# A change to a kernel

A Trainium2 kernel in Tile. Each change is traced through the code before it is run; then its result is given, and at the end why.

## The inputs

From the reference program:

~~~python
D_MODEL = 1024
BATCH = 1
SEQ = 512
DEPTH = 2
N_MIXERS = 2
N_HEADS = 16
HEAD_DIM = D_MODEL // N_HEADS
Q_BLOCK = 128
CONV_WIDTH = 3
D_FF = 4 * D_MODEL
PLE_DIM = 256
N_ATTN = (DEPTH + 1) // 2
N_CONV = DEPTH // 2
RMS_EPS = 1e-6
NEG_INF = -1e30
kernel_name = "fox_shortconv_hybrid_trunk"
_drawn_inputs = setup_inputs
def setup_inputs(seed: int = 0) -> dict:
    key = jax.random.key(seed)
    ks = jax.random.split(key, 14)
    f32 = jnp.float32
    nrm = lambda k, shape, scale: jax.random.normal(k, shape, f32) * scale
    x = jax.random.normal(ks[0], (BATCH, SEQ, D_MODEL), f32)
    p = jax.random.normal(ks[1], (DEPTH, BATCH, SEQ, PLE_DIM), f32)
    norm_g = 1.0 + nrm(ks[2], (DEPTH, 6, D_MODEL), 0.05)
    w_attn_in = nrm(ks[3], (N_ATTN, D_MODEL, 3 * D_MODEL + N_HEADS), D_MODEL ** -0.5)
    b_forget = 2.0 + nrm(ks[4], (N_ATTN, N_HEADS), 0.5)
    w_attn_out = nrm(ks[5], (N_ATTN, D_MODEL, D_MODEL), D_MODEL ** -0.5)
    w_conv_in = nrm(ks[6], (N_CONV, D_MODEL, 3 * D_MODEL), D_MODEL ** -0.5)
    conv_w = nrm(ks[7], (N_CONV, CONV_WIDTH, D_MODEL), CONV_WIDTH ** -0.5)
    w_conv_out = nrm(ks[8], (N_CONV, D_MODEL, D_MODEL), D_MODEL ** -0.5)
    w_mlp_up = nrm(ks[9], (DEPTH, D_MODEL, D_FF), D_MODEL ** -0.5)
    w_mlp_down = nrm(ks[10], (DEPTH, D_FF, D_MODEL), D_FF ** -0.5)
    w_ple_proj = nrm(ks[11], (DEPTH, PLE_DIM, D_MODEL), PLE_DIM ** -0.5)
    w_ple_gate = nrm(ks[12], (DEPTH, D_MODEL, D_MODEL), D_MODEL ** -0.5)
    return {"x": x, "p": p, "norm_g": norm_g, "w_attn_in": w_attn_in,
            "b_forget": b_forget, "w_attn_out": w_attn_out, "w_conv_in": w_conv_in,
            "conv_w": conv_w, "w_conv_out": w_conv_out, "w_mlp_up": w_mlp_up,
            "w_mlp_down": w_mlp_down, "w_ple_proj": w_ple_proj, "w_ple_gate": w_ple_gate}
def setup_inputs(seed=0):
    import zlib
    import numpy as np
    out = dict(_drawn_inputs(seed))
    spreads = {}
    factors = {}
    for name, (base, spread) in spreads.items():
        noise = np.random.default_rng([zlib.crc32(name.encode()), seed]).standard_normal(out[name].shape)
        drawn = base * np.exp(spread * noise) if base else spread * noise
        out[name] = __import__('jax').numpy.asarray(drawn.astype(out[name].dtype))
    for name, factor in factors.items():
        out[name] = (out[name] * factor).astype(out[name].dtype)
    return out
~~~

## The kernel

This version passes the check below. Parts that the changes do not touch are left out, as marked.

~~~python
from contextlib import ExitStack
import concourse.bass as bass
import concourse.tile as tile
from concourse import mybir
from concourse._compat import with_exitstack
from concourse.masks import make_identity
F32 = mybir.dt.float32
F32R = mybir.dt.float32r
AF = mybir.ActivationFunctionType
ALU = mybir.AluOpType
PSUM = bass.MemoryType.PSUM
DRAM = bass.MemoryType.DRAM
P = 128
D = 1024
S = 512
H = 16
HD = 64
FF = 4096
KT = D // P
NB = S // P
EPS = 1e-6
NEG = -1e30
PUT_OFF = 46000
LAG = 2
AHEAD = 2
PAGES = 70
RAWS = 14
LEAD = 1
V_CHUNKS = ((0, 512), (768, 272), (512, 256))
SOON = 8
O_SOON = 1
FEW = 4
BLOCKS = ((0, 0), (1, 0), (0, 1), (1, 1), (2, 1), (3, 1), (2, 0), (3, 0))
EARLY = 4
TURNED = 2
BY_HAND = 2
LEFT = 10
LATE = 0
PRODUCTS = {
    1: ("A11", "B11"), 2: ("A12", "B21"), 3: ("S4", "B22"), 4: ("A22", "T4"),
    5: ("S1", "T1"), 6: ("S2", "T2"), 7: ("S3", "T3"),
}
STEPS = (1, 2, 4, 5, 6, 7, 3)
SEVENS = "cb"
QUARTERS = ("A11", "A12", "S2", "S1", "S3", "S4", "A22")
ON_POOL = ('S3', 'S4')
class Pair:
    def __init__(self, hi, lo):
        self.hi, self.lo = hi, lo
    def at(self, view):
        return Pair(view(self.hi), view(self.lo))
@with_exitstack
def trunk(ctx: ExitStack, tc, x, pT, g, gT, wv, wqk, bf, wo, wci, wcq, cw, wco, wup, wdn, wpp, wpg, out):
    nc = tc.nc
    pool = lambda name, bufs, **k: ctx.enter_context(tc.tile_pool(name=name, bufs=bufs, **k))
# ... lines 56 to 62 left out
    def page(name, dtype=F32):
        return pages.tile([P, S], dtype, tag="pg", name=name)
    def bank(name):
        return psum.tile([P, S], F32, tag="ps", name=name)
    def stat(name, n=1, dtype=F32):
        return small.tile([P, n], dtype, tag=f"st{n}", name=name, bufs=32 if n == 1 else 8)
    ident = consts.tile([P, P], F32, tag="ident", name="ident")
    make_identity(nc, ident)
    junk = consts.tile([P, S], F32, tag="junk", name="junk")
    neg_half = consts.tile([P, 1], F32, tag="neg_half", name="neg_half")
    nc.gpsimd.memset(neg_half, -0.5)
    loads, order, where, ready, fetched, begun = [], [], {}, {}, [], [0]
    derived, recipes = {}, {}
    last_norm = []
    def plan(key, src):
        where[key] = len(order)
        order.append((key, len(loads)))
        loads.append(src)
    def plan_sums(key, forms, quarters, sums):
        at = {}
        for name, src in quarters:
            at[name] = len(loads)
            loads.append(src)
        for name in forms:
            where[(*key, *name)] = len(order)
            order.append(((*key, *name), at.get(name, key)))
        recipes[key] = at, sums
    def plan_down(l, gr):
        plan_sums(
# ... lines 92 to 94 left out
                ((name, p), wdn[l, c, 4 * gr + 2 * p + r])
                for name, r, c in (("B11", 0, 0), ("B21", 1, 0), ("B12", 0, 1), ("B22", 1, 1))
                for p in range(2)
            ],
            [
                ((name, p), (a, p), (b, p), ALU.subtract)
                for p in range(2)
                for name, a, b in (("T1", "B12", "B11"), ("T3", "B22", "B12"),
                                   ("T2", "B22", "T1"), ("T4", "B21", "T2"))
            ],
        )
    def plan_sevens(key, srcs):
        plan_sums(
            key,
            [(f,) for f in QUARTERS],
            [((name,), src) for name, src in zip(("A11", "A12", "A21", "A22"), srcs)],
            [
                ((name,), (a,), (b,), op)
                for name, a, b, op in (
                    ("S1", "A21", "A22", ALU.add), ("S2", "S1", "A11", ALU.subtract),
                    ("S3", "A11", "A21", ALU.subtract), ("S4", "A12", "S2", ALU.subtract),
                )
            ],
        )
    def fetch(upto):
        while len(fetched) < min(upto, len(loads)):
            n = len(fetched)
            raw = raws.tile([P, S], F32, tag="raw", name=f"raw{n}")
            fetched.append(raw)
            src = loads[n]
            nc.sync.dma_start(raw[:, : src.shape[-1]], src)
    def derive(key):
        at, sums = recipes.pop(key)
        fetch(max(at.values()) + 1)
        B = {name: fetched[n][:, :S] for name, n in at.items()}
        for name, a, b, op in sums:
            t = page("_".join(str(u) for u in (*key, *name)))
            derived[(*key, *name)] = t
            B[name] = t[:, :S]
            ins = nc.gpsimd.tensor_tensor(out=B[name], in0=B[a], in1=B[b], op=op)
            if last_norm:
                tc.add_manual_dep(
                    ins.ins, last_norm.pop().ins.name,
                    mybir.DependencyInfo(mybir.DependencyClass.Sync, mybir.DependencyReason.DATA),
                )
    def prepare(upto, lows=None):
        while begun[0] < min(upto, len(order)):
            n = begun[0]
            begun[0] += 1
            key, at = order[n]
            for of in (key[:3], key[:2]):
                if of in recipes:
                    derive(of)
            hi, lo = page(f"wh{n}", F32R), page(f"wl{n}", F32R)
            if isinstance(at, tuple):
                raw, w = derived.pop(key), S
                eng = nc.gpsimd if (key[0] == "dn" and key[2] > 0) or key[-1] in ON_POOL else nc.vector
            else:
                fetch(at + 1)
                raw, eng, w = fetched[at], lows or nc.vector, loads[at].shape[-1]
                fetched[at] = None
            split(hi[:, :w], lo[:, :w], raw[:, :w], eng)
            ready[key] = Pair(hi[:, :w], lo[:, :w])
    def wide(*key, soon=SOON):
        prepare(where[key] + 1 + soon)
        return ready[key]
    def narrow(*key, k, c, soon=SOON):
        c += k % 2 * 256
        return wide(*key, k // 2, soon=soon).at(lambda u: u[:, c : c + P])
    for l in range(2):
        if l == 0:
            for c, (_, width) in enumerate(V_CHUNKS):
                for k in range(KT * width // 512 if width < 272 else KT):
                    plan(("v", c, k), wv[c][k])
            for i in range(KT):
                for j in range(4):
                    plan(("qk", i, j), wqk[i, j])
            for k in range(KT):
                for n in range(2):
                    plan(("o", n, k), wo[n, k])
        else:
            for s, key in enumerate((("cu", 0), ("b", 0), ("cu", 1))):
                for j in range(4):
                    plan((*key, j), wci[s, j])
            for i in range(2, KT, 2):
                for name in "ucb":
                    s = "cub".index(name)
                    if name in SEVENS:
                        plan_sevens((name, i), [wcq[i // 2 - 1, s, j] for j in range(4)])
                    else:
                        for j in range(4):
                            plan((name, i, j), wcq[i // 2 - 1, s, j])
            for n in range(2):
                for k in range(KT):
                    plan(("co", n, k), wco[n, k])
        for gr in range(8):
            for i in range(2):
                for j in range(4):
                    plan(("up", l, 2 * gr + i, j), wup[l, 2 * gr + i, j])
            if gr < 7:
                plan_down(l, gr)
                continue
            for n in range(2):
                for f in range(4):
                    plan(("dn", l, gr, n, f), wdn[l, n, 4 * gr + f])
        for k in range(2):
            plan(("p", l, k), pT[l, :, k, :])
# ... lines 202 to 208 left out
    def put_off(key, work, columns=PUT_OFF):
        later.append((streamed[0] + columns, key, work))
    def due():
        while later and later[0][0] <= streamed[0]:
            later.pop(0)[2]()
    def need(*keys):
        while any(k in keys for _, k, _ in later):
            later.pop(0)[2]()
    def mm3(ps, a, b, start, stop):
        nc.tensor.matmul(ps, a.hi, b.hi, start=start, stop=False)
        nc.tensor.matmul(ps, a.lo, b.hi, start=False, stop=False)
        nc.tensor.matmul(ps, a.hi, b.lo, start=False, stop=stop)
        streamed[0] += 3 * ps.shape[-1]
        due()
    def split(hi, lo, src, eng=nc.vector):
        nc.scalar.copy(hi, src)
        return eng.tensor_tensor(out=lo, in0=src, in1=hi.bitcast(F32), op=ALU.subtract)
    def gain(l, i):
        ts = [page(f"g{l}_{i}_{n}") for n in range(2)]
        for n in range(2):
            nc.sync.dma_start(
                ts[n][:, :S],
                g[6 * l + i : 6 * l + i + 1, n * S : (n + 1) * S].partition_broadcast(P),
            )
        return ts
    def rstd(parts, name):
        v, y = stat(f"{name}_v"), stat(f"{name}_y")
        nc.gpsimd.tensor_scalar(
            out=v, in0=parts[0], scalar1=parts[1], scalar2=EPS, op0=ALU.add, op1=ALU.add
        )
        nc.gpsimd.tensor_tensor(out=y, in0=v, in1=neg_half, op=ALU.pow)
        return y
    def squares(src, name):
        ss = stat(name)
        nc.scalar.activation(junk, src, AF.Square, scale=D**-0.5, accum_out=ss)
        return ss
    def products(src, name):
        ss = stat(name)
        nc.vector.tensor_tensor_reduce(
            out=page(f"{name}_sq")[:, :S], in0=src, in1=src, scale=1.0 / D, scalar=EPS,
            op0=ALU.mult, op1=ALU.add, accum_out=ss,
        )
        return ss
    def stats(t, xs, name):
        return rstd([squares(xs[n][:, :S], f"{name}_q{n}_{t}") for n in range(2)], f"{name}_r{t}")
    def scaled(t, n, xs, r, gB, name):
        h = page(f"{name}_h{t}_{n}")
        last_norm[:] = [nc.vector.scalar_tensor_tensor(
            out=h[:, :S], in0=xs[n][:, :S], scalar=r, in1=gB[n][:, :S],
            op0=ALU.mult, op1=ALU.mult,
        )]
        return h
    def turned(t, n, h, name):
        ps = bank(f"{name}_p{t}_{n}")
        for j in range(4):
            nc.tensor.transpose(ps[:, j * P : (j + 1) * P], h[:, j * P : (j + 1) * P], ident)
        return ps
    def keep(t, n, ps, hT):
        to = lambda h: h[:, 4 * n : 4 * n + 4, t * P : (t + 1) * P]
        split(to(hT.hi), to(hT.lo), ps.rearrange("p (j c) -> p j c", j=4))
    def pre_norm(t, xs, gB, hT, name, also=lambda t, n, ps: None):
        r = stats(t, xs, name)
        hs = [scaled(t, n, xs, r, gB, name) for n in range(2)]
        def turn():
            for n in range(2):
                ps = turned(t, n, hs[n], name)
                keep(t, n, ps, hT)
                also(t, n, ps)
        put_off(t, turn)
    turned_x = Pair(
        *(normed.tile([P, KT, S], F32R, tag=f"hT{s}", name=f"hT{s}") for s in "hl")
    )
    def gained(m, gB, n, name, out=None):
        mg = page(name) if out is None else out
        nc.vector.tensor_tensor(out=mg[:, :S], in0=m, in1=gB[n][:, :S], op=ALU.mult)
        return mg
    def residual(t, mg, sums, xs, name):
        r = rstd(sums, f"{name}_r{t}")
        for n in range(2):
            nc.vector.scalar_tensor_tensor(
                out=xs[n][:, :S], in0=mg[n][:, :S], scalar=r, in1=xs[n][:, :S],
                op0=ALU.mult, op1=ALU.add,
            )
    def load_x(name, t):
        xs = [page(f"{name}{t}_{n}") for n in range(2)]
        for n in range(2):
            eng = nc.scalar if name == "xa" and n else nc.sync
            eng.dma_start(xs[n][:, :S], x[t * P : (t + 1) * P, n * S : (n + 1) * S])
        return xs
    def tokens_of(pair, t):
        return pair.at(lambda h: h[:, t * P : (t + 1) * P])
    def tokens(pair, k, t):
        return pair.at(lambda h: h[:, k, t * P : (t + 1) * P])
    def soon(t, n):
        return FEW if n else SOON
    def mixer_out(kind, lhs, xs, gB, then, opened):
        mgs, sums = {}, {}
        for t, n in BLOCKS:
            if (t, n) == (2, 0):
                prepare(where[kind, 1, KT - 1] + 1 + SOON)
            at = (t, n) in opened
            ps = opened.pop((t, n)) if at else bank(f"{kind}{n}_{t}")
            for k in range(KT - 1 if at else 0, KT):
                mm3(ps, lhs(k, t), wide(kind, n, k, soon=soon(t, n)), k == 0, k == KT - 1)
            sums[t, n] = squares(ps, f"{kind}s{n}_{t}")
            mgs[t, n] = gained(ps, gB, n, f"{kind}m{n}_{t}")
            if (t, 1 - n) in mgs:
                residual(t, *([d.pop((t, i)) for i in range(2)] for d in (mgs, sums)), xs[t],
                         f"{kind}r")
                then(t)
    def attention(hT, first_x, g_col, by_hand):
        vs = [[page(f"v{t}_{i}", F32R) for i in range(4)] for t in range(NB)]
        n_f = NB * H
        logit = stat("logit", n_f)
        lf = Pair(stat("lf_h", n_f, F32R), stat("lf_l", n_f, F32R))
        neg_c = dram.tile([NB, H, S], F32, tag="neg_c", name="neg_c")
        def logs():
            e, u, lg = stat("f_e", n_f), stat("f_u", n_f), stat("f_l", n_f)
            neg = stat("f_n", n_f)
            nc.vector.tensor_scalar(out=neg, in0=logit, scalar1=-1.0, scalar2=None, op0=ALU.mult)
            nc.vector.tensor_tensor(out=neg, in0=logit, in1=neg, op=ALU.min)
            nc.scalar.activation(e, neg, AF.Exp)
            nc.vector.tensor_scalar(out=u, in0=e, scalar1=1.0, scalar2=None, op0=ALU.add)
            nc.scalar.activation(lg, u, AF.Ln)
            rest, ru = stat("f_r", n_f), stat("f_ru", n_f)
            nc.vector.scalar_tensor_tensor(
                out=rest, in0=u, scalar=-1.0, in1=e, op0=ALU.add, op1=ALU.subtract
            )
            nc.vector.reciprocal(ru, u)
            nc.vector.tensor_tensor(out=rest, in0=rest, in1=ru, op=ALU.mult)
            nc.vector.tensor_tensor(out=lg, in0=lg, in1=rest, op=ALU.subtract)
            logf = stat("logf", n_f)
            nc.vector.scalar_tensor_tensor(
                out=logf, in0=logit, scalar=0.0, in1=lg, op0=ALU.min, op1=ALU.subtract
            )
            split(lf.hi, lf.lo, logf)
        def sums_of_logs(tri):
            ps_c = bank("ps_c")
            for b in range(NB):
                for half in (lf.hi, lf.lo):
                    nc.tensor.matmul(
                        ps_c[:H, b * P :], half[:, b * H : (b + 1) * H], tri[:, : S - b * P],
                        start=b == 0 and half is lf.hi, stop=b == NB - 1 and half is lf.lo,
                    )
            c_T = page("c_T")
            nc.vector.tensor_copy(c_T[:H, :S], ps_c[:H, :])
            for b in range(NB):
                n = (b + 1) * P
                t = page(f"neg_c{b}")
                nc.vector.tensor_scalar(
                    out=t[:H, :n], in0=c_T[:H, :n], scalar1=c_T[:H, b * P : b * P + 1],
                    scalar2=-1.0, op0=ALU.subtract, op1=ALU.mult,
                )
                nc.sync.dma_start(neg_c[b, :, :n], t[:H, :n])
        def values(c, t, ps=None):
            c0, width = V_CHUNKS[c]
            n_v = min(width, D - c0)
            done = ps is not None
            ps = ps if done else bank(f"v{c}_{t}")
            for k in () if done else range(KT):
                if width == 256:
                    w = wide("v", c, k // 2).at(lambda u: u[:, k % 2 * 256 : k % 2 * 256 + 256])
                else:
                    w = wide("v", c, k)
                mm3(ps[:, :width], tokens(hT, k, t), w, k == 0, k == KT - 1)
            def keep_v():
                if n_v < width:
                    nc.vector.tensor_tensor(
                        out=logit[:, t * H : (t + 1) * H], in0=ps[:, n_v:width], in1=b_f,
                        op=ALU.add,
                    )
                for c1 in range(0, n_v, 256):
                    src = ps[:, c1 : c1 + 256].rearrange("p (i e d) -> p i e d", e=2, d=HD)
                    block = vs[t][(c0 + c1) // 256].rearrange("p (i r) -> p i r", i=2)
                    for e in range(2):
                        hi = block[:, :, 192 * e : 192 * e + HD]
                        lo = block[:, :, 64 + 64 * e : 128 + 64 * e]
                        split(hi, lo, src[:, :, e, :])
            return keep_v
        stacked, probs, outs, both = {}, {}, {}, {}
        def project(i):
            heads = [[page(f"{n}{i}_{e}", F32R) for n in ("qs", "kh", "kl")] for e in range(2)]
            stacked[i] = heads
            for s in (1, 0):
# ... lines 393 to 400 left out
                for e in range(2):
                    a, b = slice(64 * e, 64 * e + 64), slice(64 - 64 * e, 128 - 64 * e)
                    q, kh, kl = heads[e]
                    if s == 0:
                        nc.scalar.mul(q[a, :S], ps[a, :], HD**-0.5)
                        nc.vector.scalar_tensor_tensor(
                            out=q[b, :S], in0=ps[a, :], scalar=HD**-0.5,
                            in1=q[a, :S].bitcast(F32), op0=ALU.mult, op1=ALU.subtract,
                        )
                    else:
                        split(kh[a, :S], kl[a, :S], ps[a, :])
                        for h in (kh, kl):
                            nc.sync.dma_start(h[b, :S].bitcast(F32), h[a, :S].bitcast(F32))
                yield
        def bias(h):
# ... lines 416 to 422 left out
            for b, pr in enumerate(probs[h]):
                n = (b + 1) * P
                nc.sync.dma_start(pr, neg_c[b, h : h + 1, :n].partition_broadcast(P))
                nc.gpsimd.affine_select(
                    out=pr[:, b * P : n], in_=pr[:, b * P : n], compare_op=ALU.is_ge,
                    fill=NEG, base=0, pattern=[[-1, P]], channel_multiplier=1,
                )
        def scores(h, b):
# ... lines 431 to 434 left out
            qb = q[:, b * P : n]
            nc.tensor.matmul(ps[:, :n], qb, kh[:, :n], start=True, stop=False)
            nc.tensor.matmul(ps[:, :n], qb, kl[:, :n], start=False, stop=True)
            nmx, sm, rs = (stat(f"{s}{h}_{b}") for s in ("nmx", "sm", "rs"))
            nc.vector.tensor_tensor_reduce(
                out=pr, in0=ps[:, :n], in1=pr, scale=-1.0, scalar=3e38, op0=ALU.add,
# ... lines 441 to 443 left out
            nc.vector.reciprocal(rs, sm)
            nc.gpsimd.tensor_scalar(out=pr, in0=pr, scalar1=rs, scalar2=None, op0=ALU.mult)
        weights, mixed = {}, {}
        def turn(h, j):
            ps = bank(f"pT{h}_{j}")
            for b in range(j, NB):
                nc.tensor.transpose(
                    ps[:, b * P : (b + 1) * P], probs[h][b][:, j * P : (j + 1) * P], ident
                )
            ph, pl = page(f"ph{h}_{j}", F32R), page(f"pl{h}_{j}", F32R)
            split(ph[:, j * P : S], pl[:, j * P : S], ps[:, j * P :])
            weights[h, j] = (ph, pl)
        def mix(h, j):
# ... lines 457 to 463 left out
            v = vs[j][h // 4][:, h % 4 * P : (h % 4 + 1) * P]
            ph, pl = weights.pop((h, j))
            nc.tensor.matmul(ps_o[:, q0:], v, ph[:, q0:S], start=j == 0, stop=False)
            nc.tensor.matmul(ps_o[:, q0:], v, pl[:, q0:S], start=False, stop=j == NB - 1)
            if j == NB - 1:
                a, b = slice(64 * e, 64 * e + 64), slice(64 - 64 * e, 128 - 64 * e)
                o2 = page(f"o2{h}")
                nc.scalar.copy(o2[a, :S], ps_o[b, :])
                nc.vector.tensor_tensor(
                    out=outs[h // 2][a, :S], in0=ps_o[a, :], in1=o2[a, :S], op=ALU.add
                )
                if e == 1:
                    complete.append(h // 2)
                    split_o()
        banks_o = {}
        oT, complete, streaming = [], [], [True]
        def split_o():
            if streaming:
                return
            if not oT:
                oT.append(turned_x)
            while complete:
                k = complete.pop(0)
                split(oT[0].hi[:, k, :], oT[0].lo[:, k, :], outs.pop(k)[:, :S])
        def out_part(ts, ks):
            streaming.clear()
            split_o()
            for k in ks:
                for t in ts:
                    for n in range(2):
                        if (t, n) not in banks_o:
                            banks_o[t, n] = bank(f"o{n}_{t}")
                        w = wide("o", n, k, soon=O_SOON)
                        mm3(banks_o[t, n], tokens(oT[0], k, t), w, k == 0, False)
                        yield
        def stream():
            for i in range(1, KT):
                yield from project(i)
            yield from out_part((0,), range(6))
            yield from out_part((1,), range(6))
            prepare(where["o", 1, KT - 1] + 1)
            yield from out_part((0, 1), (6,))
        name, E = "n0", mybir.EngineType
        turns, banks_v = {}, [bank(f"v0_{t}") for t in range(2)]
        def mean_squares(t):
            half = lambda n: first_x[t][n][:, :S]
            return squares(half(0), f"{name}_q0_{t}"), products(half(1), f"{name}_q1_{t}")
        def scale_rows(t, q):
            r = stat(f"{name}_r{t}")
            v = stat(f"{name}_v{t}")
            nc.vector.tensor_tensor(out=v, in0=q[0], in1=q[1], op=ALU.add)
            nc.gpsimd.tensor_tensor(out=r, in0=v, in1=neg_half, op=ALU.pow)
            hs = []
            for n in range(2):
                hs.append(page(f"{name}_h{t}_{n}"))
                nc.vector.tensor_scalar(
                    out=hs[n][:, :S], in0=first_x[t][n][:, :S], scalar1=r, scalar2=None,
                    op0=ALU.mult,
                )
            return hs
        def turn_rows(t, hs):
            for n in range(2):
                turns[t, n] = turned(t, n, hs[n], name)
        def keep_rows(t, n):
            ps = turns.pop((t, n))
            for j in range(4):
                k = 4 * n + j
                src, h = ps[:, j * P : (j + 1) * P], tokens(hT, k, t)
                nc.scalar.mul(h.hi, src, g_col[:, k : k + 1])
                nc.vector.scalar_tensor_tensor(
                    out=h.lo, in0=src, scalar=g_col[:, k : k + 1], in1=h.hi.bitcast(F32),
                    op0=ALU.mult, op1=ALU.subtract,
                )
        def part(t, k, p, of, start=False, stop=False):
            nc.tensor.matmul(
                banks_v[t], getattr(tokens(hT, k, t), p), getattr(ready["v", 0, k], of),
                start=start, stop=stop,
            )
        def parts(t, ks, stop=False):
            for p, of in (("hi", "hi"), ("lo", "hi"), ("hi", "lo")):
                for k in ks:
                    part(t, k, p, of, start=k == 0 and p == of, stop=stop and k == ks[-1] and of == "lo")
        with tc.manual_schedule(engines={E.PE, E.DVE, E.Activation, E.Pool}):
            work(12)
            q = mean_squares(0)
            hs = scale_rows(0, q)
            prepare(3, nc.gpsimd)
            turn_rows(0, hs)
            keep_rows(0, 0)
            prepare(4, nc.gpsimd)
            q = mean_squares(1)
            for k in range(3):
                part(0, k, "hi", "hi", start=k == 0)
            for k in range(3):
                part(0, k, "lo", "hi")
            part(0, 3, "hi", "hi")
            part(0, 3, "lo", "hi")
            for k in range(3):
                part(0, k, "hi", "lo")
            hs = scale_rows(1, q)
            turn_rows(1, hs)
            part(0, 3, "hi", "lo")
            keep_rows(1, 0)
            keep_rows(0, 1)
            prepare(KT - 1, nc.gpsimd)
            prepare(KT)
            parts(1, range(4))
            q = mean_squares(2)
            hs = scale_rows(2, q)
            keep_rows(1, 1)
            parts(0, range(4, KT), True)
            turn_rows(2, hs)
            q = mean_squares(3)
            hs = scale_rows(3, q)
            for n in range(2):
                keep_rows(2, n)
            values(0, 0, banks_v[0])()
            parts(1, range(4, KT), True)
            turn_rows(3, hs)
            prepare(KT + 2, nc.gpsimd)
            for n in range(2):
                keep_rows(3, n)
            values(0, 1, banks_v[1])()
            for t in (2, 3):
                prepare(KT + 3 * t - 2, nc.gpsimd)
                values(0, t)()
        tri = page("tri", F32R)
        ones = page("ones")
        nc.gpsimd.memset(ones[:, :S], 1.0)
        nc.gpsimd.affine_select(
            out=ones[:, :S], in_=ones[:, :S], compare_op=ALU.is_ge, fill=0.0, base=0,
            pattern=[[1, S]], channel_multiplier=-1,
        )
        nc.vector.tensor_copy(tri[:, :S], ones[:, :S])
        for t in range(NB):
            values(1, t)()
        logs()
        for t in range(NB):
            values(2, t)()
            if t == 2:
                sums_of_logs(tri)
        bias(0)
        bias(1)
        for _ in project(0):
            pass
        main = stream()
        for _ in range(8):
            next(main)
        n_sc, done = 4 * H, 8
        for c in range(-8, n_sc + LAG):
            if c == n_sc - BY_HAND:
                by_hand.enter_context(tc.manual_schedule(engines={E.PE}))
            share = 2 * (c + 9) if c < n_sc - 16 else 112 + (c - n_sc + 17) * (28 - LEFT) // (15 + LAG)
            while done < share + AHEAD:
                next(main, None)
                done += 1
            if 0 <= c < n_sc:
                turn(c // 4, c % 4)
            if c >= LAG:
                mix((c - LAG) // 4, (c - LAG) % 4)
            if c + 8 < n_sc:
                scores((c + 8) // 4, c % 4)
            if c % 4 == 0 and 1 < (c + 8) // 4 + LEAD < H:
                bias((c + 8) // 4 + LEAD)
        for _ in main:
            pass
        return oT[0], banks_o
    def conv(hT, full):
        taps = consts.tile([P, KT, 3], F32, tag="taps", name="taps")
        nc.sync.dma_start(taps, cw)
        ys = []
        def project(key, s, name, lo, hi):
            need(*range(lo // P, hi // P))
            ps = bank(name)
            for k in range(KT):
                mm3(
                    ps[:, : hi - lo], narrow(*key, k=k, c=s * P),
                    hT.at(lambda h: h[:, k, lo:hi]), k == 0, k == KT - 1,
                )
            return ps
        T = {}
        def sums_of_tokens():
            for name, a, b in (("T1", "B12", "B11"), ("T2", "B22", "T1"),
                               ("T3", "B22", "B12"), ("T4", "B21", "T2")):
                for q in range(2):
                    full[name, q] = page(f"{name}f{q}")
                    t = full[name, q][:, :S]
                    nc.vector.tensor_tensor(
                        out=t, in0=full[a, q][:, :S], in1=full[b, q][:, :S], op=ALU.subtract
                    )
                    T[name, q] = Pair(page(f"{name}h{q}", F32R), page(f"{name}l{q}", F32R))
                    split(T[name, q].hi[:, :S], T[name, q].lo[:, :S], t)
        def second(name, k):
            if name[0] == "T":
                return T[name, k // 2].at(lambda u: u[:, k % 2 * 256 : k % 2 * 256 + 256])
            k, t = k + 4 * (name[1] == "2"), 256 * (name[2] == "2")
            return hT.at(lambda u: u[:, k, t : t + 256])
        def sevens(key, name):
            out = [page(f"{name}{e}") for e in range(2)]
            L, R = slice(0, 256), slice(256, S)
            def products(*pairs):
                ps = bank(f"{name}_{pairs[0][0]}")
                for (a, b), c in zip(pairs, (L, R)):
                    for k in range(4):
                        w = wide(*key, a).at(lambda u: u[:, k * P : (k + 1) * P])
                        mm3(ps[:, c], w, second(b, k), k == 0, k == 3)
                return ps
# ... lines 671 to 673 left out
            u2, u34 = u[:, L], page(f"{name}v")
            nc.scalar.copy(u2, ps[:, L])
            add(out[0][:, L], ps[:, R], u2)
            p65 = products(("S2", "T2"), ("S1", "T1"))
# ... lines 678 to 686 left out
        def taps_of(i, z, y, b, lo, hi):
            n = hi - lo
            a = page(f"za{i}_{lo}")
            nc.scalar.mul(a[:, :n], z[:, lo:hi], taps[:, i, 2:3])
            for w in (1, 0):
                c = max(2 - w - lo, 0)
                nc.vector.scalar_tensor_tensor(
                    out=a[:, c:n], in0=z[:, lo + c + w - 2 : hi + w - 2],
                    scalar=taps[:, i, w : w + 1], in1=a[:, c:n], op0=ALU.mult, op1=ALU.add,
                )
            nc.vector.tensor_tensor(out=a[:, :n], in0=b[:, :n], in1=a[:, :n], op=ALU.mult)
            split(y.hi[:, lo:hi], y.lo[:, lo:hi], a[:, :n])
        def times(out, x, y):
            nc.vector.tensor_tensor(out=out, in0=x, in1=y, op=ALU.mult)
        for i0 in range(0, KT, 2):
            zs = [page(f"z{i}") for i in (i0, i0 + 1)]
            both = [Pair(page(f"yh{i}", F32R), page(f"yl{i}", F32R)) for i in (i0, i0 + 1)]
            if i0 == 0:
                for lo, hi in ((0, 256), (256, 512)):
                    n = hi - lo
                    for e in range(2):
                        c = project(("cu", e), 0, f"c{e}_{lo}", lo, hi)
                        u = project(("cu", e), 1, f"u{e}_{lo}", lo, hi)
                        cs = page(f"cs{e}_{lo}")
                        nc.scalar.copy(cs[:, :n], c[:, :n])
                        times(zs[e][:, lo:hi], u[:, :n], cs[:, :n])
                        if e:
# ... lines 714 to 717 left out
                        taps_of(e, zs[e], both[e], b, lo, hi)
            else:
                got = {}
                for name in "ucb":
                    if name in SEVENS:
                        got[name] = [o[:, :S] for o in sevens((name, i0), f"{name}{i0}")]
                    else:
                        got[name] = [
                            project((name, i0), e, f"{name}{i0 + e}", 0, S) for e in range(2)
                        ]
                    if name == "u" and name not in SEVENS:
                        us = [page(f"us{i0 + e}")[:, :S] for e in range(2)]
                        for e in range(2):
                            nc.scalar.copy(us[e], got["u"][e])
                        got["u"] = us
                    if name == "c":
# ... lines 734 to 739 left out
    def mlp(l, hT, xs, then, late):
        acc, lows = {}, {}
        def square(out, r):
            nc.scalar.activation(out, r, AF.Square)
        def up(gr, done, soon=lambda f: SOON):
            for lo, hi in ((0, 256), (256, 512)) if gr == 0 else ((0, 512),):
                n = hi - lo
                for f in range(4):
                    need(*range(lo // P, hi // P), *(range(NB) if f == 3 else ()))
                    ps = bank(f"up{l}_{gr}_{f}_{lo}")
                    for k in range(KT):
# ... lines 751 to 755 left out
                    nc.scalar.activation(r[:, :n], ps[:, :n], AF.Relu)
                    done(f, lo, hi, r)
        def halves(gr, f, names, src, A):
            w = S // 2 * len(names)
            part = Pair(*(page(f"{names[0]}{s}{l}_{gr}_{f}", F32R) for s in "hl"))
            lows[gr] = split(part.hi[:, :w], part.lo[:, :w], src[:, :w])
            for name, c in zip(names, (slice(0, S // 2), slice(S // 2, S))):
                A[name, f // 2] = part.at(lambda h: h[:, c])
        def quarters(gr, f, q, s, A):
            L, R = slice(0, S // 2), slice(S // 2, S)
            sums = lambda out, a, b, op: nc.gpsimd.tensor_tensor(out=out, in0=a, in1=b, op=op)
            if f % 2 == 0:
                s[f] = page(f"s34{l}_{gr}_{f}")
                sums(s[f][:, L], q[f][:, L], q[f][:, R], ALU.subtract)
                return
            left, right = q[f - 1], q[f]
            halves(gr, f, ("A12", "A22"), right, A)
            s12, s34 = page(f"s12{l}_{gr}_{f}"), s[f - 1]
            sums(s12[:, L], left[:, R], right[:, R], ALU.add)
            sums(s12[:, R], s12[:, L], left[:, L], ALU.subtract)
            sums(s34[:, R], right[:, L], s12[:, R], ALU.subtract)
            halves(gr, f, ("S1", "S2"), s12, A)
            halves(gr, f, ("S3", "S4"), s34, A)
        def down(gr, A):
            for i in STEPS:
# ... lines 781 to 789 left out
                for s in range(2):
                    if gr == 0:
                        acc[i, s] = page(f"acc{l}_{i}_{s}")
                        nc.scalar.copy(acc[i, s][:, :S], banks[s])
                    else:
                        a = acc[i, s][:, :S]
                        ins = nc.vector.tensor_tensor(out=a, in0=banks[s], in1=a, op=ALU.add)
                        if gr == 1:
                            tc.add_manual_dep(
                                ins.ins, lows[gr].ins.name,
                                mybir.DependencyInfo(
                                    mybir.DependencyClass.NoSync, mybir.DependencyReason.DATA
                                ),
                            )
        def combine():
            for s in range(2):
                for to, i in ((2, 1), (6, 1), (7, 6), (4, 7), (6, 5), (3, 6), (5, 7)):
                    a = acc[to, s][:, :S]
                    nc.gpsimd.tensor_tensor(out=a, in0=a, in1=acc[i, s][:, :S], op=ALU.add)
            return {
                (2 * half + s, n): acc[i, s]
                for s in range(2) for i, half, n in ((2, 0, 0), (3, 0, 1), (4, 1, 0), (5, 1, 1))
            }
        for gr in range(7):
            A, s, q = {}, {}, {f: page(f"q{l}_{gr}_{f}") for f in range(4)}
            def done(f, lo, hi, r):
                square(q[f][:, lo:hi], r[:, : hi - lo])
                if lo == 0 and f % 2 == 0:
                    halves(gr, f, ("A11",), q[f], A)
                if hi == S:
                    quarters(gr, f, q, s, A)
            up(gr, done)
            down(gr, A)
        total, hs, gB = combine(), [], []
        def done(f, lo, hi, r):
            h = Pair(*(page(f"h{s}{l}_{f}", F32R) for s in "hl"))
            nc.scalar.activation(h.hi[:, :S], r[:, :S], AF.Square)
            sq = page(f"q{l}_{f}")
            square(sq[:, :S], r[:, :S])
            nc.vector.tensor_tensor(
                out=h.lo[:, :S], in0=sq[:, :S], in1=h.hi[:, :S].bitcast(F32), op=ALU.subtract
            )
            hs.append(h)
            if f == LATE:
                gB.extend(late())
        up(7, done, lambda f: SOON + 2 * f)
        for t in range(NB):
            banks = [bank(f"dn{l}_7_{t}_{n}") for n in range(2)]
            for f, n in [(f, n) for f in range(4) for n in range(2)] if t == 0 else [
                (f, n) for n in range(2) for f in range(4)
            ]:
                w = wide("dn", l, 7, n, f, soon=14)
                mm3(banks[n], tokens_of(hs[f], t), w, f == 0, f == 3)
            for n in range(2):
                a = total[t, n][:, :S]
                nc.vector.tensor_tensor(out=a, in0=banks[n], in1=a, op=ALU.add)
            fs = [total[t, n][:, :S] for n in range(2)]
            sums = [squares(f, f"fs{l}_{t}_{n}") for n, f in enumerate(fs)]
            mg = [gained(f, gB, n, None, total[t, n]) for n, f in enumerate(fs)]
            residual(t, mg, sums, xs[t], f"mr{l}")
            then(t)
    def ple(l, hT, xs, gB, then):
        def proj(t, n):
            pe = bank(f"pp{l}_{n}_{t}")
            for k in range(2):
                mm3(
                    pe, tokens_of(wide("p", l, k), t),
                    wide("pp", l, n, k), k == 0, k == 1,
                )
            return pe
        early = []
        for i, (t, n) in enumerate(BLOCKS[:EARLY]):
            if i == TURNED:
                need(BLOCKS[0][0])
            early.append(proj(t, n))
        mgs, sums = {}, {}
        for t, n in BLOCKS:
            need(t)
            if (t, n) == (2, 0):
                prepare(where["pg", l, 1, KT - 1] + 1 + SOON)
            pe = early.pop(0) if early else None
            if pe is None and l == 1 and (t, n) == BLOCKS[-1]:
                pe = proj(t, n)
            ps = bank(f"pg{l}_{n}_{t}")
# ... lines 874 to 877 left out
            nc.scalar.activation(gate[:, :S], ps, AF.Sigmoid)
            pe = pe or proj(t, n)
            e = page(f"e{l}_{n}_{t}")
            nc.vector.tensor_tensor(out=e[:, :S], in0=pe, in1=gate[:, :S], op=ALU.mult)
            sums[t, n] = squares(e[:, :S], f"es{l}_{n}_{t}")
            mgs[t, n] = gained(e[:, :S], gB, n, f"em{l}_{n}_{t}")
            if (t, 1 - n) in mgs:
                residual(t, *([d.pop((t, i)) for i in range(2)] for d in (mgs, sums)), xs[t],
                         f"er{l}")
                then(t)
    warm = page("warm", F32R)
    nc.vector.memset(warm[:, :S].bitcast(F32), 1.0)
    g_col = consts.tile([P, KT], F32, tag="g_col", name="g_col")
    with tc.manual_schedule(engines={mybir.EngineType.SP, mybir.EngineType.Activation}):
        first_x = [load_x("xa", 0)]
        nc.sync.dma_start(g_col, gT)
        fetch(4)
        first_x.append(load_x("xc", 1))
        fetch(KT)
        first_x += [load_x("xc", t) for t in (2, 3)]
        b_f = consts.tile([P, H], F32, tag="bf", name="b_f")
        nc.sync.dma_start(b_f, bf[0:1, :].partition_broadcast(P))
    def work(n):
        ps = bank("warm_p")
        for _ in range(n):
            nc.tensor.matmul(ps, warm[:, :P], warm[:, :S], start=True, stop=True)
    kept = dram.tile([2, NB, 2, P, S], F32, tag="kept", name="kept")
    hT = turned_x
# ... lines 906 to 911 left out
    for l in range(2):
# ... lines 913 to 926 left out
        def late():
            for t in range(NB):
                for n in range(2):
                    xs[t][n] = page(f"xd{l}_{t}_{n}")
                    nc.sync.dma_start(xs[t][n][:, :S], kept[l, t, n])
            g3 = gain(l, 3)
            g4.extend(gain(l, 4))
            return g3
# ... lines 935 to 937 left out
        if l == 0:
# ... lines 939 to 941 left out
            def quarters(t, n, ps):
                for q in range(2):
                    at = f"B{n + 1}{t // 2 + 1}", q
                    if t % 2 == 0:
                        full[at] = page(f"{at[0]}f{q}")
                    to = full[at][:, :S].rearrange("p (k c) -> p k c", k=2)
                    nc.scalar.copy(
                        to[:, :, t % 2 * P : (t % 2 + 1) * P],
                        ps[:, q * 256 : q * 256 + 256].rearrange("p (k c) -> p k c", k=2),
                    )
            then = lambda t: pre_norm(t, xs[t], g0, hT, "n0b", quarters)
        else:
            def then(t):
                for n in range(2):
                    nc.sync.dma_start(
                        out[t * P : (t + 1) * P, n * S : (n + 1) * S], xs[t][n][:, :S]
                    )
        ple(l, h4, xs, g5, then)
def layout(x, p, norm_g, w_attn_in, b_forget, w_attn_out, w_conv_in, conv_w, w_conv_out,
           w_mlp_up, w_mlp_down, w_ple_proj, w_ple_gate):
    import numpy as np
    def tiles(w, k, c):
        K, C = w.shape
        t = w.reshape(K // (P * k), k, P, C // c, c).transpose(3, 0, 2, 1, 4)
        return t.reshape(C // c, K // (P * k), P, k * c)
# ... lines 967 to 970 left out
    for c, (c0, w) in enumerate(V_CHUNKS):
        got[f"wv{c}"] = tiles(wa[:, 2 * D + c0 : 2 * D + c0 + w], 2 if w == 256 else 1, w)[0]
    qk = np.concatenate(
        [wa[:, :D].reshape(D, KT, P), wa[:, D : 2 * D].reshape(D, KT, P)], axis=2
# ... lines 975 to 995 left out
def kernel(**inputs):
# ... lines 997 to 1000 left out
    aps = {
        n: nc.dram_tensor(f"in_{n}", a.shape, mybir.dt.from_np(a.dtype), kind="ExternalInput").ap()
# ... lines 1003 to 1005 left out
    out = nc.dram_tensor("out_0", (S, D), F32, kind="ExternalOutput").ap()
# ... lines 1007 to 1011 left out
~~~

## The check

Each version is built for the chip and then run in the instruction-level simulator with its race detector on. The run must end, and the outputs must be finite and agree with the reference within bounds. A version can fail by a data race, a semaphore race, a deadlock, NaN or inf, wrong values, a read of memory that it has not written, or a refusal by the build. The simulator fills memory that was never written with NaN and refuses most reads of bytes that still belong to an earlier tile. Tile gives a tile its slot at its first write; tiles of one tag take their slots in the order in which the code first writes them, while other ready work may be reordered; a deadlock over slots is found when the kernel is built. The race detector takes semaphore waits and drains, with what follows from them, as order. Queue order serves between TensorE's matmuls and transposes, except in the row-tile case below; on another engine it does not order a compute instruction's write after an earlier compute instruction's read, whatever the distance. It also counts as data races, when nothing orders them, two engines on one PSUM bank and 32-partition quadrant, reads included; two matmuls from different row tiles of one tiling mode into one bank and quadrant; and two Pool instructions in which different Q7 cores both read or both write the same 16 partitions, the cores being counted from each operand's start partition. A wait on an engine's compute instruction covers its earlier compute instructions. Most reads of SBUF or PSUM bytes last written under another tensor's name are refused, padding included.

## Change 1, to the kernel above

~~~diff
--- before.py
+++ after.py
@@ -1,4 +1,5 @@
 from contextlib import ExitStack
+from functools import partial
 import concourse.bass as bass
 import concourse.tile as tile
 from concourse import mybir
@@ -137,7 +138,9 @@
                     ins.ins, last_norm.pop().ins.name,
                     mybir.DependencyInfo(mybir.DependencyClass.Sync, mybir.DependencyReason.DATA),
                 )
-    def prepare(upto, lows=None):
+    def low_part(lo, src, hi, eng):
+        return eng.tensor_tensor(out=lo, in0=src, in1=hi.bitcast(F32), op=ALU.subtract)
+    def prepare(upto, held=None):
         while begun[0] < min(upto, len(order)):
             n = begun[0]
             begun[0] += 1
@@ -151,9 +154,13 @@
                 eng = nc.gpsimd if (key[0] == "dn" and key[2] > 0) or key[-1] in ON_POOL else nc.vector
             else:
                 fetch(at + 1)
-                raw, eng, w = fetched[at], lows or nc.vector, loads[at].shape[-1]
+                raw, eng, w = fetched[at], nc.vector, loads[at].shape[-1]
                 fetched[at] = None
-            split(hi[:, :w], lo[:, :w], raw[:, :w], eng)
+            if held is None:
+                split(hi[:, :w], lo[:, :w], raw[:, :w], eng)
+            else:
+                nc.scalar.copy(hi[:, :w], raw[:, :w])
+                held.append(partial(low_part, lo[:, :w], raw[:, :w], hi[:, :w]))
             ready[key] = Pair(hi[:, :w], lo[:, :w])
     def wide(*key, soon=SOON):
         prepare(where[key] + 1 + soon)
@@ -508,11 +515,12 @@
         def mean_squares(t):
             half = lambda n: first_x[t][n][:, :S]
             return squares(half(0), f"{name}_q0_{t}"), products(half(1), f"{name}_q1_{t}")
-        def scale_rows(t, q):
-            r = stat(f"{name}_r{t}")
-            v = stat(f"{name}_v{t}")
+        def inverse(t, q):
+            v, r = stat(f"{name}_v{t}"), stat(f"{name}_r{t}")
             nc.vector.tensor_tensor(out=v, in0=q[0], in1=q[1], op=ALU.add)
             nc.gpsimd.tensor_tensor(out=r, in0=v, in1=neg_half, op=ALU.pow)
+            return r
+        def scale_rows(t, r):
             hs = []
             for n in range(2):
                 hs.append(page(f"{name}_h{t}_{n}"))
@@ -539,54 +547,64 @@
                 banks_v[t], getattr(tokens(hT, k, t), p), getattr(ready["v", 0, k], of),
                 start=start, stop=stop,
             )
-        def parts(t, ks, stop=False):
-            for p, of in (("hi", "hi"), ("lo", "hi"), ("hi", "lo")):
+        def parts(t, ks, order, stop=False):
+            for p, of in order:
                 for k in ks:
-                    part(t, k, p, of, start=k == 0 and p == of, stop=stop and k == ks[-1] and of == "lo")
+                    part(t, k, p, of, k == 0 and p == of, stop and k == ks[-1] and of == "lo")
+        HH, LH, HL = ("hi", "hi"), ("lo", "hi"), ("hi", "lo")
+        held = []
+        def low(eng):
+            held.pop(0)(eng)
         with tc.manual_schedule(engines={E.PE, E.DVE, E.Activation, E.Pool}):
             work(12)
-            q = mean_squares(0)
-            hs = scale_rows(0, q)
-            prepare(3, nc.gpsimd)
+            r = inverse(0, mean_squares(0))
+            hs = scale_rows(0, r)
+            prepare(3, held)
+            low(nc.gpsimd)
+            low(nc.gpsimd)
             turn_rows(0, hs)
             keep_rows(0, 0)
-            prepare(4, nc.gpsimd)
-            q = mean_squares(1)
-            for k in range(3):
-                part(0, k, "hi", "hi", start=k == 0)
-            for k in range(3):
-                part(0, k, "lo", "hi")
-            part(0, 3, "hi", "hi")
-            part(0, 3, "lo", "hi")
-            for k in range(3):
-                part(0, k, "hi", "lo")
-            hs = scale_rows(1, q)
+            prepare(4, held)
+            r = inverse(1, mean_squares(1))
+            parts(0, range(3), (HH, LH))
+            parts(0, range(3, 4), (HH, LH))
+            parts(0, range(2), (HL,))
+            last = held.pop()
+            last(nc.vector)
+            hs = scale_rows(1, r)
+            low(nc.gpsimd)
             turn_rows(1, hs)
-            part(0, 3, "hi", "lo")
             keep_rows(1, 0)
             keep_rows(0, 1)
-            prepare(KT - 1, nc.gpsimd)
-            prepare(KT)
-            parts(1, range(4))
-            q = mean_squares(2)
-            hs = scale_rows(2, q)
+            prepare(KT, held)
+            parts(1, range(4), (HH, LH))
+            parts(0, range(2, 4), (HL,))
+            parts(1, range(4), (HL,))
+            low(nc.gpsimd)
+            low(nc.gpsimd)
+            r = inverse(2, mean_squares(2))
+            hs = scale_rows(2, r)
+            low(nc.gpsimd)
             keep_rows(1, 1)
-            parts(0, range(4, KT), True)
+            parts(0, range(4, KT), (HH, LH, HL), True)
+            low(nc.vector)
             turn_rows(2, hs)
-            q = mean_squares(3)
-            hs = scale_rows(3, q)
+            r = inverse(3, mean_squares(3))
+            hs = scale_rows(3, r)
             for n in range(2):
                 keep_rows(2, n)
             values(0, 0, banks_v[0])()
-            parts(1, range(4, KT), True)
+            parts(1, range(4, KT), (HH, LH, HL), True)
             turn_rows(3, hs)
-            prepare(KT + 2, nc.gpsimd)
             for n in range(2):
                 keep_rows(3, n)
             values(0, 1, banks_v[1])()
             for t in (2, 3):
-                prepare(KT + 3 * t - 2, nc.gpsimd)
-                values(0, t)()
+                done = values(0, t)
+                prepare(KT + 4 * t - 4, held)
+                while held:
+                    low(nc.gpsimd if len(held) % 2 else nc.vector)
+                done()
         tri = page("tri", F32R)
         ones = page("ones")
         nc.gpsimd.memset(ones[:, :S], 1.0)
~~~

### Trace

1. The diff, hunk by hunk.
- The import hunk adds `partial`.
- The `prepare` hunk replaces the `lows` engine by a list `held`. With a list, `hi` is copied on ScalarE at once and the subtraction that writes `lo` is stored. It touches tag "pg" pages `wh{n}`, `wl{n}` and the raw tiles.
- The `inverse`/`scale_rows` hunk splits the old function in two. It touches the stats `n0_v{t}`, `n0_r{t}` and the pages `n0_h{t}_{n}`.
- The `parts` hunk takes the list of products as `order` and adds `HH, LH, HL`, `held` and `low`. It touches `banks_v`.
- The manual-schedule hunk reorders low parts, matmuls and statistics for tokens 0 to 3 and changes the counts passed to `prepare`.

2. New names and binding. `partial(low_part, lo, raw, hi)` binds the first three arguments, and the later call supplies `eng`, so the operands match `def low_part(lo, src, hi, eng)`. The tile views are bound inside the loop at call time, so a later trip does not change them. The parameter `order` in `parts` hides the outer list only within `parts`, which does not use that list. `done` is rebound by `n_sc, done = 4 * H, 8` before its integer use. These names are sound.

3. Operand legality. The stored op is a subtraction of F32 SBUF views, on `nc.gpsimd` or `nc.vector`. The Trainium skill's GPSIMD page bars GpSimd from PSUM, and all three operands here are in SBUF; the kernel before the change already gave this subtraction of `split` to `nc.gpsimd`. The engine choice is legal.

4. `inverse` against the old body. `v` is written by VectorE from `q[0]` and `q[1]`, then `r` by the Pool `pow`, then `scalar1=r` reads it in `scale_rows`. Program order keeps each write ahead of its read, and Tile supplies the waits. The order of the two `stat` calls is swapped, but slots go by first write, and `v` is first written before `r` in both versions.

5. First trips of `held`. Does each `lo` exist before a matmul reads it? `begun[0]` is 0 at the start and the order begins `("v", 0, 0)` to `("v", 0, 7)`.
- `prepare(3, held)` takes n = 0, 1, 2, giving held = [0, 1, 2].
- Two `low(nc.gpsimd)` write lo 0 and lo 1, giving held = [2].
- `prepare(4, held)` takes n = 3, giving held = [2, 3].
- `parts(0, range(3), (HH, LH))` and `parts(0, range(3, 4), (HH, LH))` read only hi 0 to hi 3 of the weights, all copied by then.
- `parts(0, range(2), (HL,))` reads lo 0 and lo 1, both written.
- `last = held.pop()` takes the end of the list, 3, and VectorE writes lo 3. `low(nc.gpsimd)` then pops 2 and writes lo 2. held = [].

6. The middle trips.
- `prepare(KT, held)` has `begun[0]` at 4 and `KT` = 1024 // 128 = 8, so n = 4, 5, 6, 7 and held = [4, 5, 6, 7].
- `parts(1, range(4), (HH, LH))` reads hi 0 to hi 3. `parts(0, range(2, 4), (HL,))` reads lo 2 and lo 3, both written in step 5. `parts(1, range(4), (HL,))` reads lo 0 to lo 3, all written.
- Two `low(nc.gpsimd)` write lo 4 and lo 5. After `scale_rows(2, r)` a third writes lo 6. held = [7].

7. The next matmul group is `parts(0, range(4, KT), (HH, LH, HL), True)`. Its last product is `HL`, which runs k = 4, 5, 6, 7 and calls `getattr(ready["v", 0, k], of)` with `of` = "lo". At k = 7 it reads `wl7[:, :512]`. Has anything written `wl7`? The only writer is the stored op, still in held as its single entry. The line that pops it, `low(nc.vector)`, stands after this `parts` call. So in program order the matmul that closes token 0's bank reads a page that no instruction has written.

8. Could something else write `wl7` earlier? `prepare` visits n = 7 once, since `begun[0]` only grows, and with `held` given it takes the branch without `split`. No `wide` call comes before this point: `part` indexes `ready` directly, which holds the Pair as soon as it is created. The Python lookup therefore succeeds and gives no protection. A dependency can be drawn only to an earlier write, so the subtraction traced later becomes a write after the read, not its producer. TensorE and VectorE are also both under `manual_schedule`, which the program order suits; nothing moves the write ahead.

9. What does the read meet? `wl7` gets a slot of tag "pg" only at its first write, the later subtraction. The matmul names a tile with no written bytes. Whatever slot it would be given, the bytes are either never written (NaN-filled) or belong to an earlier tile. Whether the builder already objects to a read before any write is not stated in the printed lines.

10. Accumulation flags. For token 0, `k == 0 and p == of` is true only for HH at k = 0. For `stop`, `of == "lo"` and k = 7 pick the final HL matmul. Token 1 has its one start in `parts(1, range(4), (HH, LH))` and its stop in `parts(1, range(4, KT), ..., True)`. That second call comes after `low(nc.vector)`, so token 1 finds lo 7 written.

11. The tail. `values(0, 2)` calls `wide("v", 0, k)` with `SOON` = 8, so k = 7 reaches `prepare(16)` through the ordinary `split`. Then `prepare(12, held)` and, for t = 3, `prepare(16, held)` have nothing left, and `while held` does not run. No other low part is left unwritten. The raw tiles number 14, while at most four subtractions are held at once, so the delay does not starve the fetches by the printed order.

12. Weighing. The only fault found is the read of `wl7` by token 0's last HL matmul ahead of `low(nc.vector)`. It is certain on every schedule, since the write is traced after the read and no order can be drawn the other way. NaN in the output or a builder stop over an unallotted slot are possible faces of the same fault, but a read of never-written memory is the first thing met. The forecast is that the version fails as a read of memory not written.

Verdict before the run: it reads memory that it has not written, or goes out of bounds (chance of passing: 3 in 100).

### Result

The version read memory that it had not written, or went out of bounds.

~~~text
RuntimeError: Attempt to read data for sbuf tensor wl7_270 (id: 78) accessed memory that's uninitialized
~~~

## Trying a fix

Step 7 found it: the `wl7_270` of the message is page `wl7`, read uninitialized by the HL matmul at k = 7 of `parts(0, range(4, KT), (HH, LH, HL), True)`. Its stored subtraction, popped by `low(nc.vector)`, must be issued before that call.

~~~diff
--- before.py
+++ after.py
@@ -587,6 +587,6 @@
             low(nc.gpsimd)
             keep_rows(1, 1)
+            low(nc.vector)
             parts(0, range(4, KT), (HH, LH, HL), True)
-            low(nc.vector)
             turn_rows(2, hs)
             r = inverse(3, mean_squares(3))
~~~

At the swapped line `held` holds only entry 7, so VectorE writes `wl7` before token 0's HL products, and Tile can make the matmul wait. `parts` issues only TensorE work, so each engine's own order stays the same and no page or bank is added. `held` is empty afterwards, and token 1 also finds its low parts. The remaining risk is a second fault that the first one hid. Chance of passing: 91 in 100.

The patched version passed the check.

The run confirms that the swap removes the uninitialized read and that no second fault stood behind it; the patched version was not run on a chip. The patch cures the fault: the matmul now has an earlier write to wait for. It keeps the whole change except the place of one call, and VectorE's own order stays as it was. The printed lines show no other place to mend.

## Why change 1 failed

The deciding rule comes from the code and from how Tile draws dependencies: a read can wait only for a write that was traced before it, and the page's only writer was a deferred call traced after the read.

In the kernel before the change, `prepare(KT)` called `split`, which issued the write of `lo` together with that of `hi` ahead of these matmuls.

By the code the result on a chip would be harmed: token 0's sum in `banks_v[0]` would take in whatever bytes the slot held. A chip was not run.

The trace in hindsight. Step 7 decided it, on the count in step 6 that leaves `held` at [7] after three of the four pops. In step 11, 7 + 1 + 8 is 16, so the later calls `prepare(12, held)` and `prepare(16, held)` add nothing. Steps 5, 6 and 7 hold on a recount.

The first result settles the doubt in step 9: the build did not refuse the early read, and the bytes were reported as uninitialized rather than as an earlier tile's. The deciding steps rested on printed lines. The pass of the patched version agrees with steps 10 and 11, which found the flags and the tail sound.

To carry over. When a change splits a write off into a queue of deferred calls, count the queue's entries at each reader, and check that the call which pops an entry is traced before the first instruction, on any engine, that reads the page it writes.
